# Fifth split-weight slot for the paired-expert phase, with a running slot rotation and a smaller DMA scratch area

A Trainium2 kernel in raw Bass, reviewed for correctness before it was run.

## The reference

~~~python
import jax, jax.numpy as jnp
from jax import lax
import numpy as np
D_MODEL = 1024
BATCH = 1
SEQ = 256
DEPTH = 2
CHUNK = 64
Q_BLOCK = 128
EPS = 1e-6
N_MOD = 6
MLA_HEADS = 8
MLA_NOPE = 64
MLA_ROPE = 32
MLA_V = 64
Q_LORA = 256
KV_LORA = 128
ROPE_BASE = 10000.0
SB_HEADS = 8
SB_HEAD_DIM = 64
MLA_WIDTH = MLA_HEADS * MLA_V
SB_WIDTH = SB_HEADS * SB_HEAD_DIM
MIX_WIDTH = MLA_WIDTH + SB_WIDTH
IN_COLS = Q_LORA + KV_LORA + MLA_ROPE + 3 * SB_WIDTH
SPLIT_POINTS = (Q_LORA, Q_LORA + KV_LORA, Q_LORA + KV_LORA + MLA_ROPE,
                Q_LORA + KV_LORA + MLA_ROPE + SB_WIDTH,
                Q_LORA + KV_LORA + MLA_ROPE + 2 * SB_WIDTH)
D_FF = 2560
N_EXPERTS = 8
TOP_K = 2
D_FF_EXPERT = 3584
N_DENSE = (DEPTH + 1) // 2
N_MOE = DEPTH // 2
kernel_name = 'hymba_mla_stickbreaking_moe_adaln_chunk_causal'
def rms_norm(x, g):
    xf = x.astype(jnp.float32)
    y = xf * lax.rsqrt(jnp.mean(xf * xf, axis=-1, keepdims=True) + EPS)
    return (y * g.astype(jnp.float32)).astype(x.dtype)
def apply_rotary(x, cos, sin):
    half = x.shape[-1] // 2
    x1, x2 = x[..., :half], x[..., half:]
    cos = cos.astype(x.dtype)
    sin = sin.astype(x.dtype)
    return jnp.concatenate([x1 * cos - x2 * sin, x2 * cos + x1 * sin], axis=-1)
def swiglu(x, w_gate, w_up, w_down):
    return (jax.nn.silu(x @ w_gate) * (x @ w_up)) @ w_down
def sweep_query_blocks(q, block_fn):
    b, h, s, dq = q.shape
    nb = s // Q_BLOCK
    qb = jnp.moveaxis(q.reshape(b, h, nb, Q_BLOCK, dq), 2, 0)
    out = lax.map(lambda args: block_fn(args[0], args[1]), (qb, jnp.arange(nb)))
    return jnp.moveaxis(out, 0, 2).reshape(b, h, s, out.shape[-1])
def mla_attention(q, k, v):
    scale = (MLA_NOPE + MLA_ROPE) ** -0.5
    key_chunk = jnp.arange(k.shape[2]) // CHUNK
    def block(qblk, i):
        q_chunk = (i * Q_BLOCK + jnp.arange(Q_BLOCK)) // CHUNK
        allowed = key_chunk[None, :] <= q_chunk[:, None]
        logits = jnp.einsum('bhqd,bhkd->bhqk', qblk, k,
                            preferred_element_type=jnp.float32) * scale
        logits = jnp.where(allowed, logits, -jnp.inf)
        p = jax.nn.softmax(logits, axis=-1)
        return jnp.einsum('bhqk,bhkd->bhqd', p.astype(v.dtype), v)
    return sweep_query_blocks(q, block)
def stick_breaking_attention(q, k, v):
    scale = SB_HEAD_DIM ** -0.5
    key_idx = jnp.arange(k.shape[2])
    def block(qblk, i):
        q_idx = i * Q_BLOCK + jnp.arange(Q_BLOCK)
        strict = key_idx[None, :] < q_idx[:, None]
        z = jnp.einsum('bhqd,bhkd->bhqk', qblk, k,
                       preferred_element_type=jnp.float32) * scale
        log_keep = jnp.where(strict, jax.nn.log_sigmoid(-z), 0.0)
        key_axis = log_keep.ndim - 1
        log_stick = lax.cumsum(log_keep, axis=key_axis, reverse=True) - log_keep
        a = jnp.where(strict, jnp.exp(jax.nn.log_sigmoid(z) + log_stick), 0.0)
        return jnp.einsum('bhqk,bhkd->bhqd', a.astype(v.dtype), v)
    return sweep_query_blocks(q, block)
def token_mixer(h, cos, sin, w_in, g_q_lat, w_uq, g_kv_lat, w_ukv, g_grp_mla, g_grp_sb, w_out):
    b, s, _ = h.shape
    proj = h @ w_in
    c_q, c_kv, k_rope, q_sb, k_sb, v_sb = jnp.split(proj, SPLIT_POINTS, axis=-1)
    q = (rms_norm(c_q, g_q_lat) @ w_uq).reshape(b, s, MLA_HEADS, MLA_NOPE + MLA_ROPE)
    q_nope = q[..., :MLA_NOPE]
    q_rope = apply_rotary(q[..., MLA_NOPE:], cos[:, :, None, :], sin[:, :, None, :])
    kv = (rms_norm(c_kv, g_kv_lat) @ w_ukv).reshape(b, s, MLA_HEADS, MLA_NOPE + MLA_V)
    k_nope, v_mla = kv[..., :MLA_NOPE], kv[..., MLA_NOPE:]
    k_rope = apply_rotary(k_rope, cos, sin)
    q_mla = jnp.concatenate([q_nope, q_rope], axis=-1)
    k_mla = jnp.concatenate(
        [k_nope, jnp.broadcast_to(k_rope[:, :, None, :], (b, s, MLA_HEADS, MLA_ROPE))], axis=-1)
    o_mla = mla_attention(q_mla.transpose(0, 2, 1, 3), k_mla.transpose(0, 2, 1, 3),
                          v_mla.transpose(0, 2, 1, 3))
    o_mla = o_mla.transpose(0, 2, 1, 3).reshape(b, s, MLA_WIDTH)
    def heads(t):
        return t.reshape(b, s, SB_HEADS, SB_HEAD_DIM).transpose(0, 2, 1, 3)
    o_sb = stick_breaking_attention(heads(q_sb), heads(k_sb), heads(v_sb))
    o_sb = o_sb.transpose(0, 2, 1, 3).reshape(b, s, SB_WIDTH)
    merged = jnp.concatenate([rms_norm(o_mla, g_grp_mla), rms_norm(o_sb, g_grp_sb)], axis=-1)
    return merged @ w_out
def moe_swiglu(h, w_router, b_router, w_gate, w_up, w_down):
    b, s, d = h.shape
    t = h.reshape(b * s, d)
    logits = (t @ w_router + b_router).astype(jnp.float32)
    top_vals, top_idx = lax.top_k(logits, TOP_K)
    top_w = jax.nn.softmax(top_vals, axis=-1)
    combine = jnp.sum(jax.nn.one_hot(top_idx, N_EXPERTS, dtype=jnp.float32) * top_w[..., None],
                      axis=1).astype(t.dtype)
    out = jnp.zeros_like(t)
    for e in range(N_EXPERTS):
        out = out + combine[:, e:e + 1] * swiglu(t, w_gate[e], w_up[e], w_down[e])
    return out.reshape(b, s, d)
def setup_inputs(seed: int = 0) -> dict:
    key = jax.random.key(seed)
    ks = jax.random.split(key, 24)
    f32 = jnp.float32
    def nrm(k, shape, scale):
        return jax.random.normal(k, shape, f32) * scale
    def gain(k, shape):
        return 1.0 + 0.1 * jax.random.normal(k, shape, f32)
    offset = jax.random.randint(ks[2], (BATCH, 1), 0, 64) * CHUNK
    positions = (offset + jnp.arange(SEQ, dtype=jnp.int32)[None, :]).astype(jnp.int32)
    return {
        'x': nrm(ks[0], (BATCH, SEQ, D_MODEL), 1.0),
        'c': nrm(ks[1], (BATCH, D_MODEL), 1.0),
        'positions': positions,
        'w_ada': nrm(ks[3], (DEPTH, D_MODEL, N_MOD * D_MODEL), 0.5 * D_MODEL ** -0.5),
        'b_ada': nrm(ks[4], (DEPTH, N_MOD * D_MODEL), 0.02),
        'g_mix': gain(ks[5], (DEPTH, D_MODEL)),
        'g_ffn': gain(ks[6], (DEPTH, D_MODEL)),
        'w_in': nrm(ks[7], (DEPTH, D_MODEL, IN_COLS), D_MODEL ** -0.5),
        'g_q_lat': gain(ks[8], (DEPTH, Q_LORA)),
        'w_uq': nrm(ks[9], (DEPTH, Q_LORA, MLA_HEADS * (MLA_NOPE + MLA_ROPE)), Q_LORA ** -0.5),
        'g_kv_lat': gain(ks[10], (DEPTH, KV_LORA)),
        'w_ukv': nrm(ks[11], (DEPTH, KV_LORA, MLA_HEADS * (MLA_NOPE + MLA_V)), KV_LORA ** -0.5),
        'g_grp_mla': gain(ks[12], (DEPTH, MLA_WIDTH)),
        'g_grp_sb': gain(ks[13], (DEPTH, SB_WIDTH)),
        'w_out': nrm(ks[14], (DEPTH, MIX_WIDTH, D_MODEL), MIX_WIDTH ** -0.5),
        'w_ff_gate': nrm(ks[15], (N_DENSE, D_MODEL, D_FF), D_MODEL ** -0.5),
        'w_ff_up': nrm(ks[16], (N_DENSE, D_MODEL, D_FF), D_MODEL ** -0.5),
        'w_ff_down': nrm(ks[17], (N_DENSE, D_FF, D_MODEL), D_FF ** -0.5),
        'w_router': nrm(ks[18], (N_MOE, D_MODEL, N_EXPERTS), D_MODEL ** -0.5),
        'b_router': nrm(ks[19], (N_MOE, N_EXPERTS), 0.01),
        'w_ex_gate': nrm(ks[20], (N_MOE, N_EXPERTS, D_MODEL, D_FF_EXPERT), D_MODEL ** -0.5),
        'w_ex_up': nrm(ks[21], (N_MOE, N_EXPERTS, D_MODEL, D_FF_EXPERT), D_MODEL ** -0.5),
        'w_ex_down': nrm(ks[22], (N_MOE, N_EXPERTS, D_FF_EXPERT, D_MODEL), D_FF_EXPERT ** -0.5),
        'g_final': gain(ks[23], (D_MODEL,)),
    }
def reference(x, c, positions, w_ada, b_ada, g_mix, g_ffn, w_in, g_q_lat, w_uq, g_kv_lat,
              w_ukv, g_grp_mla, g_grp_sb, w_out, w_ff_gate, w_ff_up, w_ff_down, w_router,
              b_router, w_ex_gate, w_ex_up, w_ex_down, g_final):
    half = MLA_ROPE // 2
    inv_freq = ROPE_BASE ** (-jnp.arange(half, dtype=jnp.float32) / half)
    ang = positions.astype(jnp.float32)[..., None] * inv_freq
    cos, sin = jnp.cos(ang), jnp.sin(ang)
    c_act = jax.nn.silu(c)
    for layer in range(DEPTH):
        mod = c_act @ w_ada[layer] + b_ada[layer]
        shift_m, scale_m, gate_m, shift_f, scale_f, gate_f = [
            m[:, None, :] for m in jnp.split(mod, N_MOD, axis=-1)]
        h = rms_norm(x, g_mix[layer]) * (1.0 + scale_m) + shift_m
        mixed = token_mixer(h, cos, sin, w_in[layer], g_q_lat[layer], w_uq[layer],
                            g_kv_lat[layer], w_ukv[layer], g_grp_mla[layer], g_grp_sb[layer],
                            w_out[layer])
        x = x + gate_m * mixed
        h = rms_norm(x, g_ffn[layer]) * (1.0 + scale_f) + shift_f
        if layer % 2 == 0:
            i = layer // 2
            y = swiglu(h, w_ff_gate[i], w_ff_up[i], w_ff_down[i])
        else:
            i = layer // 2
            y = moe_swiglu(h, w_router[i], b_router[i], w_ex_gate[i], w_ex_up[i], w_ex_down[i])
        x = x + gate_f * y
    return rms_norm(x, g_final)
_drawn_inputs = setup_inputs
def setup_inputs(seed=0):
    import zlib
    import numpy as np
    out = dict(_drawn_inputs(seed))
    spreads = {}
    factors = {'g_q_lat': 3.918, 'b_router': 7.861}
    for name, (base, spread) in spreads.items():
        noise = np.random.default_rng([zlib.crc32(name.encode()), seed]).standard_normal(out[name].shape)
        drawn = base * np.exp(spread * noise) if base else spread * noise
        out[name] = __import__('jax').numpy.asarray(drawn.astype(out[name].dtype))
    for name, factor in factors.items():
        out[name] = (out[name] * factor).astype(out[name].dtype)
    return out
~~~

## The kernel before

This version passed the check below.

Parts that the change does not touch are left out, as marked.

~~~python
import math
from contextlib import ExitStack
from itertools import islice
import numpy as np
import concourse.bass as bass
from concourse import mybir
ALU = mybir.AluOpType
ACT = mybir.ActivationFunctionType
AX = mybir.AxisListType
F32 = mybir.dt.float32
F32R = mybir.dt.float32r
I32 = mybir.dt.int32
U32 = mybir.dt.uint32
P = 128
EPS = 1e-6
CHUNK = 64
MASKED = -1e30
ROPE_BASE = 10000.0
EXP_LN = "natural_log_exp_and_others"
ABSENT = 4096.0
RAW = 7
HALF = 64
SPLIT = 3
PAIR_SPLIT = 4
UNIT = 2048
TURN = (6.28125, float(np.float32(0.0019350051879882812)), float(2 * np.pi - 6.28125 - 0.0019350051879882812))
ROUND = 12582912.0
PI_IN = 3.1415925
def trunk_kernel(nc, x_in, c_in, positions, w_ada, b_ada, g_mix, g_ffn, w_in, g_q_lat, w_uq, g_kv_lat,
                 w_ukv, g_grp_mla, g_grp_sb, w_out, w_ff_gate, w_ff_up, w_ff_down, w_router, b_router,
                 w_ex_gate, w_ex_up, w_ex_down, g_final, out):
    L, D, _ = w_ada.shape
    T = x_in.shape[1]
    G = T // P
    KD = D // P
    QL, KVL = g_q_lat.shape[1], g_kv_lat.shape[1]
    MW, SW = g_grp_mla.shape[1], g_grp_sb.shape[1]
    HD = 64
    H = SW // HD
    QW = w_uq.shape[2] // H
    RO = QW - HD
    RH = RO // 2
    LAT = QL + KVL + RO
    FF = w_ff_gate.shape[2]
    E, FE = w_ex_gate.shape[1], w_ex_gate.shape[3]
    FC, EC = FF // 512, FE // 512
    assert (L, G, KD, H, E) == (2, 2, 8, 8, 8) and MW == H * HD and KVL == P and QL == 2 * P
    stream = []
    ends = {}
# ... lines 50 to 78 left out
    IN_FF = range(10, 20)
    ada_units = [(l, c, half) for l, c in chunks for half in range(2)]
    FF_FIRST = 3
# ... lines 82 to 85 left out
    for l in range(L):
# ... lines 87 to 117 left out
        if l == 0:
            n_ff = len(stream)
            done = 2 * IN_FF.start
            for j, u in enumerate(ff_order):
                add_ff(*u)
                for _ in range(ff_ada.get(j, 0)):
                    add_ada(*ada_units[done])
                    done += 1
            assert done == 2 * IN_FF.stop
            n_second = len(stream)
    N0 = len(stream)
    split_at = {}
    counts = {"split": 0, "pe": 0, "dve": 0}
    for n, s in enumerate(stream):
        split_at[n] = counts[s[3]]
        counts[s[3]] += 1
    units_of = {use: [n for n, s in enumerate(stream) if s[3] == use] for use in counts}
    S0 = counts["split"]
    NU = len(order)
    at = {u: j for j, u in enumerate(order)}
    def sb_heads(i):
        return [i, i + 2, i + 4, i + 6] if i < 2 else [4 * ((i - 2) // 2) + (i - 2) % 2 + a for a in (0, 2)]
    assert NU % RAW == 0 and NU % SPLIT == 0
    PAIRS = E // 2
    COLS = 6
    pair_order = []
    for c in range(EC):
        for who in "LS":
            pair_order += [(who, kind, c, half) for kind in ("gate", "up") for half in range(2)]
            if c > 0:
                pair_order += [(who, "down", c - 1, half) for half in range(2)]
    pair_order += [(who, "down", EC - 1, half) for who in "LS" for half in range(2)]
    PU = len(pair_order)
    pair_at = {u: j for j, u in enumerate(pair_order)}
    LAST = EC - 1
    SEL_L, SEL_S = 1, 2
    assert PU == 2 * NU and PU % RAW == 0 and PU % PAIR_SPLIT == 0
    def by_row_pairs(v):
        return v.rearrange("p (a q k) -> p a k q", a=2, k=2)
    def in_blocks(v):
        return v.rearrange("p (a k q) -> p a k q", a=2, k=2)
    with ExitStack() as ctx:
        def sb(name, shape, dt=F32, where=None):
            return (where or ctx).enter_context(nc.sbuf_tensor(name, shape, dt))
        def sem(name):
            return ctx.enter_context(nc.semaphore(name))
        bank = [ctx.enter_context(nc.psum_tensor(f"bank{i}", [P, 512], F32)) for i in range(8)]
        raw = sb("raw", [P, RAW, UNIT])
        w_hi = sb("w_hi", [P, SPLIT, UNIT], F32R)
        w_lo = sb("w_lo", [P, SPLIT, UNIT], F32R)
        x = sb("x", [P, G, D])
        y = sb("y", [P, G, D])
        mixed = ExitStack()
        sel_s = sb("sel_s", [P, G, P], where=mixed)
        sel_ts = sb("sel_ts", [P, T], F32R, where=mixed)
        now_s = sb("now_s", [P, 4], where=mixed)
        w_slot = sb("w_slot", [P, 2], where=mixed)
        mixed.close()
        gate_m = sb("gate_m", [P, D])
        gate_f = sb("gate_f", [P, D])
        early = ExitStack()
        q_t = sb("q_t", [QW, H, T], where=early)
        k_t = sb("k_t", [QW, H, T], where=early)
        early.close()
        late = ExitStack()
        more_hi = sb("more_hi", [P, UNIT], F32R, where=late)
        more_lo = sb("more_lo", [P, UNIT], F32R, where=late)
        late.close()
        h_hi = sb("h_hi", [P, KD, T], F32R)
        h_lo = sb("h_lo", [P, KD, T], F32R)
        ident = sb("ident", [P, P])
        ones = sb("ones", [P, P])
        from_here = sb("from_here", [P, P])
        before = sb("before", [P, P])
# ... lines 192 to 290 left out
        pre.close()
        unit_in = [sem(f"unit_in{i}") for i in range(RAW)]
        small_in = sem("small_in"); pos_in = sem("pos_in"); x_in_s = sem("x_in_s")
        bias_in = sem("bias_in"); router_in = sem("router_in"); final_in = sem("final_in")
# ... lines 295 to 315 left out
        gate_kept = sem("gate_kept"); up_kept = sem("up_kept"); folded = sem("folded"); fsilu = sem("fsilu")
        fact_done = sem("fact_done"); fhi_done = sem("fhi_done"); flo_done = sem("flo_done")
        sell_done = sem("sell_done"); sels_done = sem("sels_done"); now_done = sem("now_done")
        ym_tp = sem("ym_tp"); ym_done = sem("ym_done")
        hgl_ready = sem("hgl_ready"); hgl_high = sem("hgl_high"); hgl_done = sem("hgl_done")
        hgs_ready = sem("hgs_ready"); hgs_high = sem("hgs_high"); hgs_done = sem("hgs_done")
        tl_ready = sem("tl_ready"); tl_done = sem("tl_done"); ts_ready = sem("ts_ready"); ts_done = sem("ts_done")
        esilu = sem("esilu"); ea_done = sem("ea_done")
        e_tp = sem("e_tp"); ehi_done = sem("ehi_done"); elo_done = sem("elo_done")
        yel_done = sem("yel_done"); yll_done = sem("yll_done"); yes_done = sem("yes_done"); yls_done = sem("yls_done")
        sc_ready = sem("sc_ready"); acc_done = sem("acc_done")
        fin_acc = sem("fin_acc"); fin_x = sem("fin_x"); fin_y = sem("fin_y")
        x_sel = sem("x_sel"); x_hg_ready = sem("x_hg_ready"); x_high = sem("x_high"); x_hg = sem("x_hg")
        x_sw_tp = sem("x_sw_tp"); x_sw = sem("x_sw"); x_silu = sem("x_silu"); x_ea = sem("x_ea"); x_tp = sem("x_tp")
        x_ehi = sem("x_ehi"); x_elo = sem("x_elo"); x_ye = sem("x_ye"); x_yl = sem("x_yl"); x_sc = sem("x_sc")
        x_acc = sem("x_acc"); x_now = sem("x_now"); x_zero = sem("x_zero"); x_added = sem("x_added")
        out_done = sem("out_done")
        act_own = sem("act_own"); dve_own = sem("dve_own"); pool_own = sem("pool_own")
        ONE_LAYER = 3
        block = ctx.enter_context(nc.Block())
        def unit_view(n):
            _, k, cols, _ = stream[n]
            return raw[:, n % RAW, 0:k * cols].rearrange("p (k n) -> p k n", k=k)
        pair_hi = [w_hi[:, i, :] for i in range(SPLIT)] + [more_hi[:, :]]
        pair_lo = [w_lo[:, i, :] for i in range(SPLIT)] + [more_lo[:, :]]
        def unit_wait(eng, n):
            eng.wait_ge(unit_in[n % RAW], 16 * (n // RAW + 1))
        @block.sync
        def _(sp):
            def load(n):
                if n >= RAW:
                    old = n - RAW
                    sp.wait_ge({"split": lo_done, "pe": plain_used, "dve": vec_used}[stream[old][3]], split_at[old] + 1)
                sp.dma_start(unit_view(n), stream[n][0]).then_inc(unit_in[n % RAW], 16)
            r1 = b_ada.rearrange("l (r p) -> (l r) p", p=P)
            nb = L * 6 * KD
            sp.dma_start(rows2[0:8, :], c_in.rearrange("b (r p) -> (b r) p", p=P)).then_inc(small_in, 16)
            sp.dma_start(rows2[8:12, :], g_q_lat.rearrange("l (r p) -> (l r) p", p=P)).then_inc(small_in, 16)
            sp.dma_start(rows2[12:14, :], g_kv_lat).then_inc(small_in, 16)
            sp.dma_start(rows2[14:22, :], g_grp_mla.rearrange("l (r p) -> (l r) p", p=P)).then_inc(small_in, 16)
            sp.dma_start(rows2[22:30, :], g_grp_sb.rearrange("l (r p) -> (l r) p", p=P)).then_inc(small_in, 16)
            sp.dma_start(rows1[0:nb, :], r1).then_inc(small_in, 16)
            sp.dma_start(rows1[nb:nb + 16, :], g_mix.rearrange("l (r p) -> (l r) p", p=P)).then_inc(small_in, 16)
            sp.dma_start(rows1[nb + 16:nb + 32, :], g_ffn.rearrange("l (r p) -> (l r) p", p=P)).then_inc(small_in, 16)
            for n in range(2):
                load(n)
            sp.dma_start(x[:, :, :], x_in[0].rearrange("(g p) d -> p g d", p=P)).then_inc(x_in_s, 16)
            with nc.allow_non_contiguous_dma(reason="256 positions, one to a partition"):
                sp.dma_start(pos_i[:, :], positions[0].rearrange("(g p) -> p g", p=P)).then_inc(pos_in, 16)
            bias = lambda l, part: b_ada[l:l + 1, part * D:(part + 1) * D].to_broadcast([P, D])
            for n in range(2, N0):
                if n == 10:
                    for part, t in ((2, gate_m), (5, gate_f)):
                        sp.dma_start(t[:, :], bias(0, part)).then_inc(bias_in, 16)
                if n == n_ff + 8:
                    sp.wait_ge(x_done, 4)
                    sp.dma_start(gate_m[:, :], bias(1, 2)).then_inc(bias_in, 16)
                if n == n_second + RAW + 1:
                    sp.wait_ge(x_done, 8)
                    sp.dma_start(gate_f[:, :], bias(1, 5)).then_inc(bias_in, 16)
                load(n)
            def load_expert_unit(n, kind, c, half, e):
                slot = n % RAW
                if kind == "down":
                    r0 = c * 512 + half * 256
# ... lines 381 to 387 left out
                sp.dma_start(dst, src).then_inc(unit_in[slot], 16)
            def load_pair(done, of_l, of_s, first=False):
                at_s = []
                for j, (who, kind, c, half) in enumerate(pair_order):
                    if who == "S" and not at_s:
                        at_s.append(of_s())
                    if first and j < RAW:
                        old = N0 + j - RAW
                        sp.wait_ge({"split": lo_done, "pe": plain_used, "dve": vec_used}[stream[old][3]], split_at[old] + 1)
                    else:
                        sp.wait_ge(lo_done, done + (S0 + j - RAW + 1))
                    load_expert_unit(N0 + j, kind, c, half, of_l if who == "L" else at_s[0])
            sp.dma_start(final_gain[:, :], g_final.rearrange("(o d) -> o d", o=1).to_broadcast([P, D])).then_inc(final_in, 16)
            sp.dma_start(wr[:, :, :], w_router[0].rearrange("(k p) e -> p k e", p=P)).then_inc(router_in, 16)
            sp.dma_start(br[:, :], b_router[0:1, :].to_broadcast([P, E])).then_inc(router_in, 16)
            def expert_at(q, least):
                sp.wait_ge(order_ready, 1)
                return sp.value_load(order_i[0:1, bass.ds(q, 1)], min_val=least, max_val=E - 1)
            load_pair(0, 0, lambda: expert_at(1, 1), first=True)
            with sp.Fori(1, PAIRS) as p:
                load_pair(p * PU, expert_at(p * 2, 1), lambda: expert_at(p * 2 + 1, 1))
            sp.wait_ge(place_done, 1)
            more = sp.value_load(full_i[0:1, 0:1])
            with sp.If(more > P):
                with sp.Fori(0, E) as q:
                    e = expert_at(q, 0)
                    for j, (kind, c, half) in enumerate(order):
                        sp.wait_ge(lo_done, q * NU + (S0 + E * NU + j - RAW + 1))
                        load_expert_unit(N0 + j, kind, c, half, e)
            for g in range(G):
                sp.wait_ge(fin_y, g + 1)
# ... lines 419 to 450 left out
        def _(act_e):
# ... lines 452 to 456 left out
            def hi(s):
                n = units_of["split"][s]
                words = stream[n][1] * stream[n][2]
                unit_wait(act_e, n)
                if s >= SPLIT:
                    act_e.wait_ge(split_used, s - SPLIT + 1)
                act_e.activation(w_hi[:, s % SPLIT, 0:words], raw[:, n % RAW, 0:words], ACT.Copy).then_inc(hi_done, 1)
            def rstd_of(m, n):
                act_e.wait_ge(var_done, m + 1)
                link(act_e.activation(rstd[:, 0:n], squares[:, 0:n], ACT.Ln))
                act_e.activation(rstd[:, 0:n], rstd[:, 0:n], ACT.Exp, scale=-0.5).then_inc(rstd_done, 1)
            def evacuate(m, dst, gain, shift):
                for k in range(KD):
                    if k % 2 == 0:
                        act_e.wait_ge(h_tp, 4 * m + k // 2 + 1)
                    src = bank[k // 2][:, (k % 2) * T:(k % 2 + 1) * T]
                    if shift is None:
                        act_e.activation(dst[:, k, :], src, ACT.Copy, scale=gain(k)).then_inc(hf_done, 1)
                    else:
                        act_e.activation(dst[:, k, :], src, ACT.Identity, bias=shift(k), scale=gain(k)).then_inc(hf_done, 1)
            def hi_of(n, dst, raw_at, used_at):
                act_e.wait_ge(unit_in[(N0 + n) % RAW], raw_at)
                act_e.wait_ge(split_used, used_at)
                act_e.activation(dst, raw[:, (N0 + n) % RAW, :], ACT.Copy).then_inc(hi_done, 1)
            def pair_hi_of(p, j):
                hi_of(j, pair_hi[j % PAIR_SPLIT], p * (16 * PU // RAW) + 16 * ((N0 + j) // RAW + 1),
                      p * PU + (S0 + max(j - PAIR_SPLIT + 1, 0 if p == 0 else -PU)))
            act_e.wait_ge(small_in, 16 * 8)
            act_e.activation(rows2[0:8, :], rows2[0:8, :], ACT.Silu).then_inc(c_silu, 1)
            s = 0
            for l in range(L):
                act_e.preload_act_table_set(EXP_LN)
                m = ONE_LAYER * l
                gcol = lambda i: (lambda k, i=i: mod[:, l, i, 1, k:k + 1])
                scol = lambda i: (lambda k, i=i: mod[:, l, i, 0, k:k + 1])
                if l == 0:
                    act_e.wait_ge(x_in_s, 16)
                else:
                    hi(s); s += 1
                    hi(s); s += 1
                for g in range(G):
                    if l > 0:
                        act_e.wait_ge(x_done, 8 * l - 1 + g)
                    act_e.activation(y[:, g, :], x[:, g, :], ACT.Square, accum_out=squares[:, g:g + 1]).then_inc(sq_done, 1)
                rstd_of(4 * l, G)
                if l == 0:
                    hi(s); s += 1
                act_e.wait_ge(mod_done, 4 * l + 2)
                evacuate(m, hf, gcol(0), scol(0))
# ... lines 506 to 596 left out
                rstd_of(4 * l + 2, 4)
                evacuate(m + 1, hf, lambda k: cols2[:, (14 + 4 * l + k if k < 4 else 22 + 4 * l + k - 4):][:, 0:1], None)
                hi(s); s += 1
                if l == 0:
# ... lines 601 to 649 left out
            def pair(p):
                def used(u):
                    act_e.wait_ge(split_used, p * PU + (S0 + pair_at[u] + 1))
                def silu_l(c):
                    used(("L", "gate", c, 1))
# ... lines 655 to 669 left out
                for j, u in enumerate(pair_order):
                    who, kind, c, half = u
                    if p > 0 or j >= PAIR_SPLIT:
                        pair_hi_of(p, j)
                    if u == ("L", "up", 0, 0) and p > 0:
                        act_e.wait_ge(split_used, p * PU + S0)
                        weighted_rows()
                    if u == ("S", "gate", 0, 1):
# ... lines 678 to 703 left out
                            evacuate_l(p + 1, 1)
            act_e.preload_act_table(ACT.Silu)
            pair_hi_of(0, 2)
            evacuate_l(0, 0)
            pair_hi_of(0, 3)
            evacuate_l(0, 1)
            for p in range(PAIRS):
                pair(p)
            act_e.wait_ge(split_used, S0 + E * NU)
            weighted_rows()
            def rest_rows():
                for i in range(2):
                    act_e.activation(ye_hi[:, i * 512:(i + 1) * 512], bank[4 + i][:, :], ACT.Copy).then_inc(x_ye, 1)
            def rest_of_expert(q):
                def used(u):
                    act_e.wait_ge(split_used, q * NU + (S0 + E * NU + at[u] + 1))
                def high_t(c):
                    act_e.wait_ge(x_tp, q * EC + (c + 1))
                    act_e.activation(e_hi[:, :, :], bank[2][:, :].rearrange("p (k t) -> p k t", t=P),
                                     ACT.Copy).then_inc(x_ehi, 1)
                for j, u in enumerate(order):
                    kind, c, half = u
                    hi_of(j, w_hi[:, j % SPLIT, :], q * (16 * NU // RAW) + 16 * ((N0 + E * NU + j) // RAW + 1),
                          q * NU + (S0 + E * NU + j - SPLIT + 1))
                    if u == ("gate", 0, 0):
                        for i in range(2):
                            act_e.wait_ge(x_hg_ready, q * 2 + (i + 1))
                            act_e.activation(hg_hi[:, 4 * i:4 * i + 4, :],
                                             bank[6 + i][:, :].rearrange("p (k t) -> p k t", t=P), ACT.Copy).then_inc(x_high, 1)
                    if u == ("gate", 0, 1):
                        act_e.wait_ge(split_used, q * NU + (S0 + E * NU))
                        rest_rows()
                    if u == ("gate", 1, 0):
                        act_e.wait_ge(x_sw_tp, q + 1)
                        act_e.activation(sel_t[:, :], bank[3][:, 0:T], ACT.Copy).then_inc(x_sw, 1)
                    if (kind, half) == ("up", 1):
                        if c > 0:
                            high_t(c - 1)
                        used(("gate", c, 1))
                        act_e.activation(in_blocks(e_act[:, :]), by_row_pairs(bank[0][:, :]), ACT.Silu).then_inc(x_silu, 1)
                    if u == ("down", LAST, 0):
                        high_t(LAST)
            act_e.wait_ge(place_done, 1)
            more = act_e.value_load(full_i[0:1, 0:1])
            with act_e.If(more > P):
                with act_e.Fori(0, E) as q:
                    rest_of_expert(q)
                act_e.wait_ge(split_used, S0 + 2 * E * NU)
                rest_rows()
                act_e.wait_ge(x_added, 1)
# ... lines 754 to 759 left out
        def _(dve):
# ... lines 761 to 765 left out
            def lo(s):
                n = units_of["split"][s]
                words = stream[n][1] * stream[n][2]
                dve.wait_ge(hi_done, s + 1)
                dve.tensor_tensor(w_lo[:, s % SPLIT, 0:words], raw[:, n % RAW, 0:words],
                                  w_hi[:, s % SPLIT, 0:words].bitcast(F32), ALU.subtract).then_inc(lo_done, 1)
            nsq = [0]
            def variance(cols):
# ... lines 774 to 841 left out
            def rotation_angles():
# ... lines 843 to 856 left out
                link(dve.tensor_scalar(rest[:, 1, :, :], rest[:, 1, :, :], float(np.pi / 2), None, ALU.add))
                dve.tensor_scalar(rest[:, :, :, :], rest[:, :, :, :], PI_IN, -PI_IN, ALU.min, ALU.max).then_inc(angles, 1)
                dve.wait_ge(trig_done, 1)
                for i in range(2):
# ... lines 861 to 874 left out
            for l in range(L):
                m = ONE_LAYER * l
                RM = 4 if l == 0 else IN_FF.stop
# ... lines 878 to 951 left out
                for i in range(6 + 2):
                    if 1 <= i <= 6:
# ... lines 954 to 956 left out
                        kb = keep[:, j if j < 2 else 2 + j % 2, :]
                        dve.scalar_tensor_tensor(out=kb, in0=zm[:, j % 3, :], scalar=0.0, in1=kb, op0=ALU.max,
                                                 op1=ALU.add).then_inc(keep_done, 1)
                    if i >= 2:
# ... lines 961 to 965 left out
                    if i < 6:
# ... lines 967 to 984 left out
                        link(dve.tensor_tensor(pr, bank[4][:, :].rearrange("p (h k) -> p h k", k=w), mk, ALU.add))
                        dve.tensor_reduce(neg_max[:, c0:c0 + heads], pr, AX.X, ALU.max, negate=True).then_inc(max_done, 1)
                    if i == 3:
                        lo(s); s += 1
# ... lines 989 to 1024 left out
                for c in range(2):
                    add_gated(gate_m, (ends["out", l, 0], ends["out", l, 1]), {0: 5 * l + 1, 2: 5 * l + 2},
                              lambda i: probs[:, i, :], (c,))
                    if (l, c) == (0, 0):
                        dve.wait_ge(crossed, 10)
# ... lines 1030 to 1035 left out
                if l == 0:
# ... lines 1037 to 1049 left out
                        dve.wait_ge(a_done, 2 * c + 1)
                        dve.tensor_tensor(a_lo[:, c % 2, :, :], act[:, :, :], a_hi[:, c % 2, :, :].bitcast(F32),
                                          ALU.subtract).then_inc(a_done, 1)
                    for j, (kind, c, half) in enumerate(ff_order):
                        if j >= FF_FIRST:
                            lo(s); s += 1
                        for _ in range(ff_ada.get(j, 0)):
                            sum_unit()
                        if (kind, c, half) == ("gate", 1, 1):
                            gated_ff(0)
                        if (kind, half) == ("down", 1) and c + 1 < FC:
                            gated_ff(c + 1)
                    for half in range(2):
                        gate_half(half, 10 + half, gate_f, half, gate_f[:, half * 512:(half + 1) * 512], 2)
                    lo(s); s += 1
                    lo(s); s += 1
                    dve.wait_ge(gate_done, 4)
                    add_gated(gate_f, (ends["down", FC - 1],) * 2, {0: 3, 1: 4, 2: 5},
                              lambda i: act[:, 2 * i:2 * i + 2, :].rearrange("p a t -> p (a t)"))
            def lo_of(n, hi, lo, hi_at):
                dve.wait_ge(hi_done, hi_at)
                dve.tensor_tensor(lo, raw[:, (N0 + n) % RAW, :], hi.bitcast(F32), ALU.subtract).then_inc(lo_done, 1)
            def pair_lo_of(p, j):
                i = j % PAIR_SPLIT
                lo_of(j, pair_hi[i], pair_lo[i], p * PU + (S0 + j + 1))
            pair_lo_of(0, 0)
            pair_lo_of(0, 1)
            dve.wait_ge(router_in, 32)
            dve.wait_ge(lgt_ready, 1)
            dve.tensor_copy(logits_t[:, :], bank[4][0:E, 0:T]).then_inc(lgt_done, 1)
            dve.wait_ge(lg_ready, 1)
            link(dve.tensor_tensor(logits[:, :, :], bank[6][:, 0:G * E].rearrange("p (g e) -> p g e", e=E),
                                   br[:, :].rearrange("p (o e) -> p o e", o=1).to_broadcast([P, G, E]), ALU.add))
            for g in range(G):
                ins = dve.max(top[:, g, :], logits[:, g, :])
                own[0] += 1
                ins.then_inc(dve_own, 1)
            dve.wait_ge(dve_own, own[0])
            for g in range(G):
                ins = dve.max_index(topi[:, g, :], top[:, g, :], logits[:, g, :])
                own[0] += 1
                ins.then_inc(dve_own, 1)
            dve.tensor_tensor(tw[:, :, 0], top[:, :, 1], top[:, :, 0], ALU.subtract).then_inc(rd_done, 1)
            dve.wait_ge(dve_own, own[0])
            link(dve.tensor_copy(topf[:, :, :], topi[:, :, :]))
            for g in range(G):
                for i in range(2):
# ... lines 1097 to 1109 left out
            dve.wait_ge(pos_ready, 1)
            by_expert = lambda t: t.rearrange("p g e -> p e g")
            words = [0]
            def scratch(*shape):
# ... lines 1114 to 1144 left out
            n7 = E - 1
            across_row = lambda v: v.rearrange("p (o f) -> p o f", o=1).to_broadcast([P, n7, n7])
            across_col = lambda v: v.rearrange("p (e o) -> p e o", o=1).to_broadcast([P, n7, n7])
            link(dve.tensor_tensor(under, across_row(key[:, 1:E]), across_col(key[:, 1:E]), ALU.is_lt))
            link(dve.tensor_reduce(rank, under, AX.X, ALU.add))
# ... lines 1150 to 1166 left out
            link(dve.tensor_copy(now_s[:, :], place[:, 1, 0:4]))
            link(dve.tensor_tensor(full[:, :], place[:, 0, 5:6], place[:, E - 2, 5:6], ALU.max))
            link(dve.scalar_tensor_tensor(out=full[:, :], in0=place[:, E - 1, 5:6], scalar=float(P // HALF), in1=full[:, :],
                                          op0=ALU.mult, op1=ALU.max))
            dve.tensor_copy(full_i[:, :], full[:, :]).then_inc(place_done, 1)
            def weighted_low_rows(n):
# ... lines 1173 to 1200 left out
            def pair(p):
                def gated_l(c):
                    dve.wait_ge(esilu, p * EC + (c + 1))
                    dve.wait_ge(split_used, p * PU + (S0 + pair_at["L", "up", c, 1] + 1))
                    dve.tensor_tensor(in_blocks(e_act[:, :]), in_blocks(e_act[:, :]), by_row_pairs(bank[1][:, :]), ALU.mult).then_inc(ea_done, 1)
                def low_l(c):
# ... lines 1207 to 1289 left out
            def rest_of_expert(q):
                def used(u):
                    dve.wait_ge(split_used, q * NU + (S0 + E * NU + at[u] + 1))
                def gated(c):
                    dve.wait_ge(x_silu, q * EC + (c + 1))
# ... lines 1295 to 1300 left out
                for j, u in enumerate(order):
                    kind, c, half = u
                    lo_of(j, w_hi[:, j % SPLIT, :], w_lo[:, j % SPLIT, :], q * NU + (S0 + E * NU + j + 1))
                    if u == ("gate", 0, 0):
                        for i in range(2):
# ... lines 1306 to 1352 left out
        def _(pe):
            mm = pe.matmul
            def product(o, lh, ll, rh, rl, first, last):
                mm(o, lh, rh, start=first, stop=False, skip_group_check=True)
                mm(o, lh, rl, start=False, stop=False, skip_group_check=True)
                return mm(o, ll, rh, start=False, stop=last, skip_group_check=True)
            plain = [0]
            def plain_unit():
# ... lines 1361 to 1375 left out
            def split_unit():
                n = units_of["split"][s[0]]
                _, k, cols, _ = stream[n]
                sl = s[0] % SPLIT
                s[0] += 1
                pe.wait_ge(lo_done, s[0])
                f = lambda w: w[:, sl, 0:k * cols].rearrange("p (k n) -> p k n", k=k)
                return f(w_hi), f(w_lo)
            def transposes(m, ready):
                pe.wait_ge(y_done, ready)
# ... lines 1386 to 1392 left out
            def operand_slices(m, kk):
                if m is not None and kk % 2 == 0:
                    pe.wait_ge(h_done, 8 * m + kk + 2)
            def rows_product(banks, cols, m=None, by_group=False):
                for half in range(2):
                    wh, wl = split_unit()
# ... lines 1399 to 1435 left out
            for l in range(L):
                m = ONE_LAYER * l
                RM = 4 if l == 0 else IN_FF.stop
# ... lines 1439 to 1499 left out
                for i in range(6 + 3):
# ... lines 1501 to 1520 left out
                    if 1 <= i <= 6:
# ... lines 1522 to 1528 left out
                        if j >= 2:
                            for a, h in enumerate(sb_heads(j)):
                                last = mm(bank[1][:, a * T + P:(a + 1) * T], ones[:, :],
                                          keep[:, h % 2, (h // 2) * P:(h // 2 + 1) * P], start=False, stop=a == 1,
                                          skip_group_check=True)
                        last.then_inc(cs_ready, 1)
# ... lines 1535 to 1556 left out
                    if i >= 3:
# ... lines 1558 to 1560 left out
                        for a, h in enumerate(sb_heads(j)):
                            if j < 2:
                                last = mm(bank[3][:, h * HD:(h + 1) * HD], sticks[:, j % 2, a * P:(a + 1) * P],
                                          v_sb[:, 1, h * HD:(h + 1) * HD], start=(j == 0 and a == 0), stop=False,
                                          skip_group_check=True)
                            else:
# ... lines 1567 to 1634 left out
            pe.wait_ge(ch_done, 1)
            o = lambda i: bank[5][:, i * E:(i + 1) * E]
            mm(o(0), before[:, :], chosen[:, 0, :], start=True, stop=True, skip_group_check=True)
            mm(o(1), before[:, :], chosen[:, 1, :], start=False, stop=False, skip_group_check=True)
            mm(o(1), ones[:, :], chosen[:, 0, :], start=False, stop=True, skip_group_check=True)
            mm(o(2), ones[:, :], chosen[:, 0, :], start=False, stop=False, skip_group_check=True)
            mm(o(2), ones[:, :], chosen[:, 1, :], start=False, stop=True, skip_group_check=True).then_inc(pos_ready, 1)
            def gather_l(n, half):
                pe.wait_ge(sell_done, n * 2 + 2)
# ... lines 1644 to 1655 left out
            def selection(by, weights, ready):
                for g in range(G):
                    pe.transpose(bank[0][:, g * P:(g + 1) * P], by[:, g, :], ident[:, :])
                for g in range(G):
                    last = mm(bank[0][:, T:T + 1], by[:, g, :], weights[:, 2 + g:3 + g], start=False, stop=g == 1,
                              skip_group_check=True)
                last.then_inc(ready, 1)
            def scatter(n):
                pe.wait_ge(yll_done, n * 2 + 2)
                pe.wait_ge(yls_done, n * 2 + 2)
                for i in range(4):
                    g, half = i // 2, i % 2
                    ts, cs = slice(g * P, (g + 1) * P), slice(half * 512, (half + 1) * 512)
                    mm(bank[4 + i][:, :], sel_t[:, ts], ye_hi[:, cs], start=True, stop=False, skip_group_check=True)
                    mm(bank[4 + i][:, :], sel_t[:, ts], ye_lo[:, cs], start=False, stop=False, skip_group_check=True)
                    mm(bank[4 + i][:, :], sel_ts[:, ts], ys_hi[:, cs], start=False, stop=False, skip_group_check=True)
                    mm(bank[4 + i][:, :], sel_ts[:, ts], ys_lo[:, cs], start=False, stop=True,
                       skip_group_check=True).then_inc(sc_ready, 1)
            def pair(p):
                def unit(u):
                    j = pair_at[u]
                    pe.wait_ge(lo_done, p * PU + (S0 + j + 1))
                    k = 2 if u[1] == "down" else 4
                    f = lambda w: w[j % PAIR_SPLIT].rearrange("p (k n) -> p k n", k=k)
                    return f(pair_hi), f(pair_lo)
                def into_l(kind, c, b):
                    for half in range(2):
                        wh, wl = unit(("L", kind, c, half))
                        if (kind, c) == ("gate", 0):
                            pe.wait_ge(hgl_done, p * 2 + (half + 1))
                        for k in range(4):
                            kk = 4 * half + k
                            last = product(bank[b][:, :], hg_hi[:, kk, :], hg_lo[:, kk, :], wh[:, k, :], wl[:, k, :],
                                           kk == 0, kk == 7)
                        last.then_inc(split_used, 1)
                def into_s(kind, c, b):
                    for half in range(2):
                        wh, wl = unit(("S", kind, c, half))
                        if (kind, c, half) == ("gate", 0, 0):
                            pe.wait_ge(hgs_done, p + 1)
                        for k in range(4):
                            kk = 4 * half + k
                            mm(bank[b][:, :], gs_pack[:, kk, :], wh[:, k, :], start=kk == 0, stop=False, skip_group_check=True)
                            last = mm(bank[b][:, :], gs_pack[:, kk, :], wl[:, k, :], start=False, stop=kk == 7,
                                      skip_group_check=True)
                        last.then_inc(split_used, 1)
                def turn_l(c):
# ... lines 1703 to 1726 left out
                def down_s(c):
                    for pair_of in range(2):
                        pe.wait_ge(flo_done, p * EC + (c + 1))
                        wh, wl = unit(("S", "down", c, pair_of))
                        for half in range(2):
                            for k in range(2):
                                kk = 2 * pair_of + k
                                cs = slice(half * 512, (half + 1) * 512)
                                mm(bank[6 + half][:, :], f_pack[:, kk, :], wh[:, k, cs], start=c == 0 and kk == 0,
                                   stop=False, skip_group_check=True)
                                last = mm(bank[6 + half][:, :], f_pack[:, kk, :], wl[:, k, cs], start=False,
                                          stop=c == LAST and kk == 3, skip_group_check=True)
                        last.then_inc(split_used, 1)
# ... lines 1740 to 1804 left out
            def rest_of_expert(q):
                def unit(u):
                    j = at[u]
                    pe.wait_ge(lo_done, q * NU + (S0 + E * NU + j + 1))
                    sl = j % SPLIT
                    k = 2 if u[0] == "down" else 4
                    f = lambda w: w[:, sl, :].rearrange("p (k n) -> p k n", k=k)
                    return f(w_hi), f(w_lo)
                def into(kind, c, b):
                    for half in range(2):
# ... lines 1815 to 1851 left out
                    into("up", c, 1)
                    if c > 0:
                        down(c - 1, 0)
                        down(c - 1, 1)
                    if c == LAST - 1:
                        pe.wait_ge(x_acc, q * 4 + 4)
                        rest_gather(q + 1)
                act_t(LAST)
                down(LAST, 0)
                down(LAST, 1)
            more = pe.value_load(full_i[0:1, 0:1])
            with pe.If(more > P):
                pe.wait_ge(fin_x, 4)
                rest_gather(0)
                with pe.Fori(0, E) as q:
                    rest_of_expert(q)
                rest_scatter(E)
_INS = ["x", "c", "positions", "w_ada", "b_ada", "g_mix", "g_ffn", "w_in", "g_q_lat", "w_uq", "g_kv_lat", "w_ukv",
        "g_grp_mla", "g_grp_sb", "w_out", "w_ff_gate", "w_ff_up", "w_ff_down", "w_router", "b_router", "w_ex_gate",
        "w_ex_up", "w_ex_down", "g_final"]
def kernel(**inputs):
    import concourse.bacc as bacc
    from concourse.bass_utils import run_bass_kernel_spmd
    nc = bacc.Bacc("TRN2", target_bir_lowering=False, num_devices=1)
    arrays, args = {}, []
    for name in _INS:
        a = np.ascontiguousarray(inputs[name])
        arrays[f"in_{name}"] = a
        args.append(nc.dram_tensor(f"in_{name}", a.shape, mybir.dt.from_np(a.dtype), kind="ExternalInput").ap())
    shape = inputs["x"].shape
    out = nc.dram_tensor("out_trunk", shape, F32, kind="ExternalOutput").ap()
    trunk_kernel(nc, *args, out)
    r = run_bass_kernel_spmd(nc, [arrays], core_ids=[0])
    return r.results[0]["out_trunk"]
~~~

## The change

The paired-expert phase splits each streamed weight unit into a high and a low float32r part held in a ring of slots. The change deepens that ring from four to five, so ScalarE and VectorE can prepare weights further ahead of TensorE. A pair's 84 units are not a multiple of five, so the slot comes from the running index `(p * PU + j) % PAIR_SPLIT` on all three engines. The dynamic DMA scratch shrinks to make room for the two 8 KiB tensors, and the fallback loop, which keeps three slots, now waits for the preceding units to be consumed before it restarts its ring.

~~~diff
--- before.py
+++ after.py
@@ -20,9 +20,9 @@
 ABSENT = 4096.0
 RAW = 7
 HALF = 64
 SPLIT = 3
-PAIR_SPLIT = 4
+PAIR_SPLIT = 5
 UNIT = 2048
 TURN = (6.28125, float(np.float32(0.0019350051879882812)), float(2 * np.pi - 6.28125 - 0.0019350051879882812))
 ROUND = 12582912.0
 PI_IN = 3.1415925
@@ -150,9 +150,9 @@
     PU = len(pair_order)
     pair_at = {u: j for j, u in enumerate(pair_order)}
     LAST = EC - 1
     SEL_L, SEL_S = 1, 2
-    assert PU == 2 * NU and PU % RAW == 0 and PU % PAIR_SPLIT == 0
+    assert PU == 2 * NU and PU % RAW == 0
     def by_row_pairs(v):
         return v.rearrange("p (a q k) -> p a k q", a=2, k=2)
     def in_blocks(v):
         return v.rearrange("p (a k q) -> p a k q", a=2, k=2)
@@ -164,8 +164,10 @@
         bank = [ctx.enter_context(nc.psum_tensor(f"bank{i}", [P, 512], F32)) for i in range(8)]
         raw = sb("raw", [P, RAW, UNIT])
         w_hi = sb("w_hi", [P, SPLIT, UNIT], F32R)
         w_lo = sb("w_lo", [P, SPLIT, UNIT], F32R)
+        fifth_hi = sb("fifth_hi", [P, UNIT], F32R)
+        fifth_lo = sb("fifth_lo", [P, UNIT], F32R)
         x = sb("x", [P, G, D])
         y = sb("y", [P, G, D])
         mixed = ExitStack()
         sel_s = sb("sel_s", [P, G, P], where=mixed)
@@ -335,10 +337,10 @@
         block = ctx.enter_context(nc.Block())
         def unit_view(n):
             _, k, cols, _ = stream[n]
             return raw[:, n % RAW, 0:k * cols].rearrange("p (k n) -> p k n", k=k)
-        pair_hi = [w_hi[:, i, :] for i in range(SPLIT)] + [more_hi[:, :]]
-        pair_lo = [w_lo[:, i, :] for i in range(SPLIT)] + [more_lo[:, :]]
+        pair_hi = [w_hi[:, i, :] for i in range(SPLIT)] + [more_hi[:, :], fifth_hi[:, :]]
+        pair_lo = [w_lo[:, i, :] for i in range(SPLIT)] + [more_lo[:, :], fifth_lo[:, :]]
         def unit_wait(eng, n):
             eng.wait_ge(unit_in[n % RAW], 16 * (n // RAW + 1))
         @block.sync
         def _(sp):
@@ -478,9 +480,9 @@
                 act_e.wait_ge(unit_in[(N0 + n) % RAW], raw_at)
                 act_e.wait_ge(split_used, used_at)
                 act_e.activation(dst, raw[:, (N0 + n) % RAW, :], ACT.Copy).then_inc(hi_done, 1)
             def pair_hi_of(p, j):
-                hi_of(j, pair_hi[j % PAIR_SPLIT], p * (16 * PU // RAW) + 16 * ((N0 + j) // RAW + 1),
+                hi_of(j, pair_hi[(p * PU + j) % PAIR_SPLIT], p * (16 * PU // RAW) + 16 * ((N0 + j) // RAW + 1),
                       p * PU + (S0 + max(j - PAIR_SPLIT + 1, 0 if p == 0 else -PU)))
             act_e.wait_ge(small_in, 16 * 8)
             act_e.activation(rows2[0:8, :], rows2[0:8, :], ACT.Silu).then_inc(c_silu, 1)
             s = 0
@@ -723,9 +725,9 @@
                                      ACT.Copy).then_inc(x_ehi, 1)
                 for j, u in enumerate(order):
                     kind, c, half = u
                     hi_of(j, w_hi[:, j % SPLIT, :], q * (16 * NU // RAW) + 16 * ((N0 + E * NU + j) // RAW + 1),
-                          q * NU + (S0 + E * NU + j - SPLIT + 1))
+                          q * NU + (S0 + E * NU + max(j - SPLIT + 1, 0)))
                     if u == ("gate", 0, 0):
                         for i in range(2):
                             act_e.wait_ge(x_hg_ready, q * 2 + (i + 1))
                             act_e.activation(hg_hi[:, 4 * i:4 * i + 4, :],
@@ -1069,9 +1071,9 @@
             def lo_of(n, hi, lo, hi_at):
                 dve.wait_ge(hi_done, hi_at)
                 dve.tensor_tensor(lo, raw[:, (N0 + n) % RAW, :], hi.bitcast(F32), ALU.subtract).then_inc(lo_done, 1)
             def pair_lo_of(p, j):
-                i = j % PAIR_SPLIT
+                i = (p * PU + j) % PAIR_SPLIT
                 lo_of(j, pair_hi[i], pair_lo[i], p * PU + (S0 + j + 1))
             pair_lo_of(0, 0)
             pair_lo_of(0, 1)
             dve.wait_ge(router_in, 32)
@@ -1675,9 +1677,9 @@
                 def unit(u):
                     j = pair_at[u]
                     pe.wait_ge(lo_done, p * PU + (S0 + j + 1))
                     k = 2 if u[1] == "down" else 4
-                    f = lambda w: w[j % PAIR_SPLIT].rearrange("p (k n) -> p k n", k=k)
+                    f = lambda w: w[(p * PU + j) % PAIR_SPLIT].rearrange("p (k n) -> p k n", k=k)
                     return f(pair_hi), f(pair_lo)
                 def into_l(kind, c, b):
                     for half in range(2):
                         wh, wl = unit(("L", kind, c, half))
@@ -1871,9 +1873,9 @@
         "w_ex_up", "w_ex_down", "g_final"]
 def kernel(**inputs):
     import concourse.bacc as bacc
     from concourse.bass_utils import run_bass_kernel_spmd
-    nc = bacc.Bacc("TRN2", target_bir_lowering=False, num_devices=1)
+    nc = bacc.Bacc("TRN2", target_bir_lowering=False, num_devices=1, dynamic_dma_scratch_size=512)
     arrays, args = {}, []
     for name in _INS:
         a = np.ascontiguousarray(inputs[name])
         arrays[f"in_{name}"] = a
~~~

## The check

The check is the build for the chip, then a run in the instruction-level simulator with its race detector on. The run must end, and the outputs must be finite and agree with the reference within bounds. The ways it can end:

A. it passes
B. a data race: two accesses to the same memory (SBUF, PSUM or DRAM) that nothing orders, a PSUM bank conflict among them
C. a semaphore race: a wait that different increments can meet, or an increment or clear that is not ordered with a wait and can change what the wait sees
D. deadlock or hang: instructions wait on each other for ever, whether the build finds the cycle, the simulator stops, or the run times out
E. NaN or inf turns up in an output or on the way
F. wrong values: finite, but they differ from the reference by more than the check allows
G. a read of memory that was never written or still holds another tile's data, or an access out of bounds
H. the build refuses the kernel: no space, an operand or instruction that the hardware rules do not allow, or a check of the builder such as low-precision accumulation
I. the chip stops the program with an error

## The review, before the run

**Sizes.** EC = 3584/512 = 7, so NU = 42 and PU = 84. 84 % 7 = 0, so raw slots still line up. 84 % 5 = 4, so pairs start at split slots 0, 4, 3 and 2. ScalarE, VectorE and TensorE use the same formula, so they agree on the slot.

**Slot reuse.** `pair_hi_of` waits for `p * PU + (S0 + j - 4)` uses once j ≥ 4, or for any j when p > 0. That is exactly "unit j-5 consumed". Safe across pair boundaries.

**Handover to the fallback.** `max(j - SPLIT + 1, 0)` makes the first three fallback units wait for all S0 + 336 earlier uses. Five slots therefore cannot collide with three. For later q the wait is stricter, but it needs only the previous expert's units, so no cycle is visible.

**Overlay.** `more_hi` and `more_lo` share space with `h_hi` and `h_lo`. Slot 3 is still first written at p = 0, j = 3, as before. The fifth pair has its own allocation, outside the closed stacks, so nothing else writes those bytes.

**Space.** Two tensors of 2048 words add 16 KiB per partition. The SBUF page of the Trainium skill puts the descriptor carveout at 16 KiB, so a value of 512 would return 15.5 KiB. The last 512 bytes must come from slack that cannot be seen here. The visible DMAs are issued from SP, which does not use that ring. Some build risk remains.

**Prologue count: the least trusted place.** ScalarE prepares the first units of pair 0 by hand. Visible are `pair_hi_of(0, 2)` and `pair_hi_of(0, 3)`; units 0 and 1 must come earlier. The loop then runs `if p > 0 or j >= PAIR_SPLIT:`.
- At PAIR_SPLIT = 4 the loop resumed at j = 4, so nothing was missed.
- At 5 it resumes at j = 5, and no `pair_hi_of(0, 4)` has been added.
- Untouched code cannot contain that call, because the old version would then have prepared unit 4 twice.

Unit 4 is `("S", "gate", 0, 0)`, and its slot is `fifth_hi`. The trace for p = 0:
- After hi(0..3), `hi_done` is S0+4. hi(5) writes slot 0 once unit 0 is used and raises the count to S0+5.
- The lo of unit 4 waits for `hi_done` ≥ S0+5. The increment of hi(5) satisfies it, although `fifth_hi` has no writer yet.
- If VectorE's hidden loop has the same guard, lo(4) is skipped too. lo(5) then raises `lo_done` to S0+5, and `into_s` multiplies with `fifth_hi` and `fifth_lo`, both never written.
- The first writer of slot 4 is hi(9), which waits for `split_used` ≥ S0+5, that is, until unit 4 has been read.

Either way an engine reads SBUF that was never written, which the simulator holds as NaN. The counters let it through because they count increments, not unit numbers.

**Secondary effects.** The `unit_in` wait for unit 4's raw slot is gone. lo(4), if issued, reads `raw` without a wait on its own DMA. SP can also issue load 11 into that slot with nothing waiting on load 4. `hi_done` also ends one short: 335 increments against the last pair unit's wait for S0+336, so the run would finally hang if nothing stopped it sooner. An earlier hang is possible if a hidden wait depends on the one-unit lag.

**Numerics.** The split arithmetic is unchanged; the five-slot ring would give identical values if it were filled.

Chances: A 2, B 23, C 2, D 10, E 14, F 1, G 39, H 8, I 1.

Forecast: G.

## The result

The version read memory that it had not written, or went out of bounds.

~~~text
RuntimeError: Attempt to read data for sbuf tensor fifth_hi (id: 9) accessed memory that's uninitialized
~~~

## The repair

A later version passed the same check. Against the failing version:

~~~diff
--- before.py
+++ after.py
@@ -665,19 +665,19 @@
                 def keep_up(c):
                     used(("S", "up", c, 1))
                     act_e.activation(in_blocks(u_pre[:, :]), by_row_pairs(bank[3][:, :]), ACT.Copy).then_inc(up_kept, 1)
                 def silu_s(c):
                     act_e.wait_ge(folded, p * EC + (c + 1))
                     act_e.activation(f_act[:, :, :], bank[2][:, 0:4 * HALF].rearrange("p (k t) -> p k t", t=HALF),
                                      ACT.Silu).then_inc(fsilu, 1)
                 for j, u in enumerate(pair_order):
                     who, kind, c, half = u
-                    if p > 0 or j >= PAIR_SPLIT:
+                    if p > 0 or j >= 4:
                         pair_hi_of(p, j)
                     if u == ("L", "up", 0, 0) and p > 0:
                         act_e.wait_ge(split_used, p * PU + S0)
                         weighted_rows()
                     if u == ("S", "gate", 0, 1):
                         silu_l(0)
                         evacuate_s(p)
                     if u == ("L", "gate", 1, 0):
                         keep_gate(0)
~~~

## Why

**The lines.** The change sets `PAIR_SPLIT = 5`, and an unchanged line on ScalarE uses that name for a second purpose:

`if p > 0 or j >= PAIR_SPLIT:`

Here it does not mean the depth of the ring. It means how many units of pair 0 were already prepared by hand before the loop, and that number is still four. `pair_hi_of(0, 2)` and `pair_hi_of(0, 3)` are printed. Units 0 and 1 must also be prepared ahead of the loop, because the old version passed with the loop starting at j = 4. With the guard at 5, no one calls `pair_hi_of(0, 4)`.

**The order of events for p = 0.**
1. Units 0 to 3 are prepared and `hi_done` stands at S0+4.
2. At j = 4, `("S", "gate", 0, 0)`, ScalarE skips the split. Its slot is 4 % 5 = 4, which is `fifth_hi`.
3. At j = 5 ScalarE writes slot 0 once `split_used` reaches S0+1. `hi_done` becomes S0+5.
4. The low part of unit 4 waits for `p * PU + (S0 + j + 1)`, which is S0+5. The increment of unit 5 meets that wait.
5. VectorE reads `hi.bitcast(F32)` with `hi` equal to `fifth_hi`, which no instruction has written. The next writer, unit 9, needs `split_used` at S0+5, so it comes after TensorE has used unit 4.

The tool names the tensor but not the engine. That VectorE was the reader is inferred. The repair leaves VectorE alone, yet the repaired version passes. So VectorE must already have been issuing the low part of unit 4, or `fifth_lo` and `lo_done` would still be wrong. TensorE cannot have read the slot earlier, since it waits for `lo_done` at S0+5.

**The repair.** One line changes, to `if p > 0 or j >= 4:`. Unit 4 of pair 0 is now split in the loop. Its `split_used` wait is S0 + max(4 − 5 + 1, 0) = S0, so that wait covers only the units before the pair phase. It also waits for its raw slot's `unit_in`, which the skipped call would have done. `fifth_hi` is written before `hi_done` reaches S0+5, and each later count again belongs to the unit that its waiter means. Over four pairs `hi_done` gains 336 increments instead of 335. This cures the fault and does not merely silence the check.

**Lines with no part in the failure.** The repair leaves all of these as they were:
- the rotation `(p * PU + j) % PAIR_SPLIT` on the three engines;
- the dropped assertion;
- the `fifth_hi` and `fifth_lo` allocations;
- `max(j - SPLIT + 1, 0)` in the fallback;
- `dynamic_dma_scratch_size=512`.

The failing run reached the simulator, so the allocations and the scratch size were accepted.

**Not settled.** The skipped call also left VectorE's read of `raw` for unit 4 without a wait on its DMA. Whether the race detector would have reported that next is not shown. Nor is it shown whether the fallback under `more > P` ran in the passing check.

## On a chip

It would do harm on a chip by the code's own logic (not run): the subtraction and the matmuls would take whatever bytes `fifth_hi` held. The low part subtracts those same bytes and `into_s` adds both products, so the error could partly cancel; how wrong that weight unit came out would depend on the bytes. `hi_done` would also end one short, at S0+335 against the last pair unit's wait for S0+336, so the kernel would hang at the latest there. This rests on the code's counts; no chip run is shown.

## The review in hindsight

The review named the cause and the letter. The deciding step was to ask which units the prologue covers: "it resumes at j = 5, and no `pair_hi_of(0, 4)` has been added". It closed the gap left by the omitted lines with a sound argument: a hidden call would have prepared unit 4 twice in the old version. It then showed that the count from unit 5 satisfies the waiter for unit 4, so that waiter is released to read an unwritten slot and does not hang.

It kept two branches open, with VectorE either issuing or skipping the low part of unit 4. The guard was in omitted lines, so the hedge was fair; the repair now excludes the skipped branch.

The review put 14 on E, beside its remark that the simulator holds unwritten SBUF "as NaN"; the run does not contradict that remark. The run shows that the read itself was refused, before any NaN could travel to an output.

## What to carry to other kernels

When a ring's depth constant changes, search for every use of the name and ask of each whether it means the depth or something that only happened to equal it, such as the number of units a prologue prepares. Then list by unit number who prepares each one across the prologue and the first loop trip. A semaphore that counts increments cannot tell that a unit was skipped: the next unit's increment can release the waiter, which then reads a slot that the skipped unit never filled.
